# A change to a kernel

A Trainium2 kernel in raw Bass. Each change is traced through the code before it is run; then its result is given, and at the end why.

## The inputs

From the reference program:

~~~python
D_MODEL = 1024
BATCH = 1
SEQ = 512
DEPTH = 1
CHUNK = 64
HEAD_DIM = 64
SB_HEADS = 8
FOX_HEADS = 8
SB_WIDTH = SB_HEADS * HEAD_DIM
FOX_WIDTH = FOX_HEADS * HEAD_DIM
MIX_WIDTH = SB_WIDTH + FOX_WIDTH
FFN_HIDDEN = 2816
Q_BLOCK = 128
N_SUBLAYERS = 3
EPS = 1e-6
IN_COLS = 3 * SB_WIDTH + 4 * FOX_WIDTH + FOX_HEADS
kernel_name = 'hybrid_stickbreak_forgetting_macaron_block'
_drawn_inputs = setup_inputs
def setup_inputs(seed: int = 0) -> dict:
    key = jax.random.key(seed)
    ks = jax.random.split(key, 24)
    f32 = jnp.float32
    def nrm(k, shape, s):
        return jax.random.normal(k, shape, f32) * s
    def gain(k, shape):
        return 1.0 + 0.05 * jax.random.normal(k, shape, f32)
    d = D_MODEL
    return {
        'x': jax.random.normal(ks[0], (BATCH, SEQ, d), f32),
        'c': jax.random.normal(ks[1], (BATCH, d), f32),
        'w_ada': nrm(ks[2], (DEPTH, d, 3 * N_SUBLAYERS * d), 0.5 * d ** -0.5),
        'b_ada': nrm(ks[3], (DEPTH, 3 * N_SUBLAYERS * d), 0.02),
        'g_ffn1': gain(ks[4], (DEPTH, d)),
        'w_ffn1_up': nrm(ks[5], (DEPTH, d, 2 * FFN_HIDDEN), d ** -0.5),
        'w_ffn1_down': nrm(ks[6], (DEPTH, FFN_HIDDEN, d), FFN_HIDDEN ** -0.5),
        'g_mix': gain(ks[7], (DEPTH, d)),
        'w_in': nrm(ks[8], (DEPTH, d, IN_COLS), d ** -0.5),
        'b_forget': 2.0 + 0.5 * jax.random.normal(ks[9], (DEPTH, FOX_HEADS), f32),
        'g_fox_q': gain(ks[10], (DEPTH, HEAD_DIM)),
        'g_fox_k': gain(ks[11], (DEPTH, HEAD_DIM)),
        'g_sb_out': gain(ks[12], (DEPTH, SB_WIDTH)),
        'g_fox_out': gain(ks[13], (DEPTH, FOX_WIDTH)),
        'w_out': nrm(ks[14], (DEPTH, MIX_WIDTH, d), MIX_WIDTH ** -0.5),
        'g_ffn2': gain(ks[15], (DEPTH, d)),
        'w_ffn2_up': nrm(ks[16], (DEPTH, d, 2 * FFN_HIDDEN), d ** -0.5),
        'w_ffn2_down': nrm(ks[17], (DEPTH, FFN_HIDDEN, d), FFN_HIDDEN ** -0.5),
        'g_final': gain(ks[18], (d,)),
    }
def setup_inputs(seed=0):
    import zlib
    import numpy as np
    out = dict(_drawn_inputs(seed))
    spreads = {}
    factors = {'g_ffn1': 7.599,
     'g_mix': 3.992,
     'g_fox_q': 8.0,
     'g_fox_k': 8.0,
     'g_sb_out': 27.889,
     'g_fox_out': 42.478,
     'g_ffn2': 7.903}
    for name, (base, spread) in spreads.items():
        noise = np.random.default_rng([zlib.crc32(name.encode()), seed]).standard_normal(out[name].shape)
        drawn = base * np.exp(spread * noise) if base else spread * noise
        out[name] = __import__('jax').numpy.asarray(drawn.astype(out[name].dtype))
    for name, factor in factors.items():
        out[name] = (out[name] * factor).astype(out[name].dtype)
    return out
~~~

## The kernel

This version passes the check below. Parts that the changes do not touch are left out, as marked.

~~~python
from contextlib import ExitStack
import concourse.bass as bass
from concourse import mybir
ALU = mybir.AluOpType
ACT = mybir.ActivationFunctionType
F32 = mybir.dt.float32
F32R = mybir.dt.float32r
BF16 = mybir.dt.bfloat16
AX_X = mybir.AxisListType.X
EXP_LN_SET = "natural_log_exp_and_others"
P = 128
SEQ = 512
TB = SEQ // P
D = 1024
KC = D // P
FFN = 2816
FC = FFN // P
HD = 64
# ... lines 19 to 31 stand in the diff
N_MIX = 4 * 2 + 2 * JOBS + (JOBS - SBJ)
T_OUT = T_MIX + N_MIX
T_UP2 = T_OUT + KC
T_DOWN2 = T_UP2 + 2 * FC
N_TILES = T_DOWN2 + 2 * len(NAT_PARTS)
RAW = 4
SPLIT = 2
UNITS = (
# ... lines 40 to 47 left out
def chunks():
# ... lines 49 to 56 left out
    assert tile == T_MIX + N_MIX
# ... lines 58 to 63 stand in the diff
    array = {"proj": 12, "scores": 4, "values": 4, "turn": 2}
    spent, since = [0], {}
# ... lines 66 to 70 left out
    def move(force=False):
        if not chains or (chains[0][0][0] == "stat" and not force and spent[0] - since["chain"] < LAG):
            return
        stage = chains[0].pop(0)
# ... lines 75 to 81 left out
    def tick(force=False):
# ... lines 83 to 91 left out
    queue = [(c, part, half) for c, chunk in enumerate(CHUNKS)
             for part in range(2 if chunk[0] == "v" else 1) for half in range(2)]
    at_start = 8
    total = len(queue)
    def unread():
        return ([c for _, c in evacs]
                + [norms[chain[0][1]][2] for chain in chains
                   if norms[chain[0][1]][2] is not None and chain[0][0] != "part"])
# ... lines 100 to 105 stand in the diff
                return False
            while any(set(banks_of(c)) & set(banks_of(x)) for x in unread()):
                tick(True)
        queue.pop(0)
        emit("proj", tile + part, c, half)
        if half == 1:
            splits.append(("split", tile + part + SPLIT))
            if kind != "v" or part == 1:
                if kind in "qk" and n >= SBJ:
                    head_norm(kind, n, c)
                else:
                    evacs.append(("evac", c))
        return True
    def made_first(j):
        return ([("evac", c) for c, chunk in enumerate(CHUNKS) if chunk[0] in "qk" and chunk[1] == j < SBJ]
                + [("part", m) for m, norm in enumerate(norms) if norm[0] in "qk" and norm[1] == j])
# ... lines 122 to 127 stand in the diff
        split()
# ... lines 129 to 131 left out
    for p, (j, u) in enumerate(units):
        before = units[p - 1] if p else None
        due = min(total, at_start + PACE * (p + 1) // 10)
        while u == 0 and any(step in made_first(j) for step in evacs + [chain[-1] for chain in chains]):
            tick(True)
        emit("scores", j, u)
# ... lines 138 to 144 stand in the diff
        if u == 1 and j:
# ... lines 146 to 175 left out
):
    ctx = ExitStack()
    with ctx:
        def sem(name):
            return ctx.enter_context(nc.semaphore(name))
# ... lines 181 to 187 left out
        def at(name, shape, dt, offset):
            return nc.alloc_sbuf_tensor_at(name, shape, dt, offset=slab_base + offset)
        def keep(name, shape, dt=F32):
            t = at(name, shape, dt, top[0])
            top[0] += size(shape, dt)
            return t
        slab_base = nc.sbuf_base - 207 * 1024
        xT = keep("xT", [P, KC, SEQ])
        w_raw = keep("w_raw", [P, RAW, WS])
        w_hi = keep("w_hi", [P, SPLIT, WS], F32R)
        w_lo = keep("w_lo", [P, SPLIT, WS], F32R)
        ident = keep("ident", [P, P])
        ident_bf = keep("ident_bf", [P, P], BF16)
        mask_strict = keep("mask_strict", [P, P], BF16)
        mask_causal = keep("mask_causal", [P, P], BF16)
        pair_mean = keep("pair_mean", [P, P])
        ones = keep("ones", [P, 1])
# ... lines 205 to 211 stand in the diff
        cond = keep("cond", [P, KC])
# ... lines 213 to 215 left out
        tmp_a = keep("tmp_a", [P, 2, SEQ])
        tmp_b = keep("tmp_b", [P, 2, SEQ])
        ssum = keep("ssum", [P, SEQ])
        rstd = keep("rstd", [P, SEQ])
        h_offset = top[0]
        h_hi = keep("h_hi", [P, KC, SEQ], F32R)
        h_lo = keep("h_lo", [P, KC, SEQ], F32R)
        region = top[0]
        hid_hi = at("hid_hi", [P, FC, SEQ], F32R, region)
        hid_lo = at("hid_lo", [P, FC, SEQ], F32R, region + FC * SEQ * 4)
        ada_w = at("ada_w", [P, 2, KC, P], F32, region + 2 * FC * SEQ * 4)
# ... lines 227 to 232 stand in the diff
        diag = at("diag", [P, KC, P], F32, h_offset + (TB + 2) * D * 4)
# ... lines 234 to 248 left out
        wf_hi = at("wf_hi", [P, KC, P], F32R, beyond)
        wf_lo = at("wf_lo", [P, KC, P], F32R, beyond + 3 * SEQ * 4)
# ... lines 251 to 256 stand in the diff
        ada_in = [sem("ada_loaded0"), sem("ada_loaded1")]
        gfin_in = sem("gfin_in")
        consts = sem("consts")
        w_hi_done, w_lo_done, w_used = sem("w_hi_done"), sem("w_lo_done"), sem("w_used")
        vec_turned, vec_cols = sem("vec_turned"), sem("vec_cols")
        cond_ready = sem("cond_ready")
        x_turned = sem("x_turned")
# ... lines 264 to 271 stand in the diff
        wf_split, wf_split_hi, f_logit, f_act, f_dve = (
            sem("wf_split"), sem("wf_split_hi"), sem("f_logit"), sem("f_act"), sem("f_dve"))
        chunk_hi, qk_ready, v_ready = (
            sem("chunk_hi"), sem("qk_ready"), sem("v_ready"))
# ... lines 276 to 287 left out
        out_acc, gacc_done, diag_done, row_done, row_copied = (
            sem("out_acc"), sem("gacc_done"), sem("diag_done"), sem("row_done"), sem("row_copied"))
# ... lines 290 to 297 left out
        ada_v = w_ada.rearrange("o (k p) n -> (o p) k n", p=P)
        def col(row, n=1):
            return vcol[:, row:row + n]
        R_BADA, R_G = 0, (NADA, NADA + KC, NADA + 2 * KC)
        R_GO = NADA + 3 * KC
        R_C = R_GO + JOBS
        R_GQ, R_GK = R_C + KC, R_C + KC + 1
        def tile8(buf, slot, k=KC):
            return buf[:, slot, 0:WS].rearrange("p (k n) -> p k n", k=KC)[:, 0:k, :]
# ... lines 307 to 310 left out
        def turned(u):
# ... lines 312 to 314 left out
                return [(u // 3, slice(2, 9, 3), slice(0, 3)), (u // 3, slice(0, 1), slice(3, 4))]
# ... lines 316 to 321 stand in the diff
            what, n, _, _ = CHUNKS[ci]
# ... lines 323 to 344 left out
        def _(pool):
            g = nc.gpsimd
            made = [0]
            def link(ins):
                made[0] += 1
                ins.then_inc(consts, 1)
                pool.wait_ge(consts, made[0])
# ... lines 352 to 373 stand in the diff
                g.memset(part.bitcast(F32), 0.0).then_inc(mix_zero, 1)
                pool.wait_ge(mix_zero, n + 1)
        @block.sync
        def _(sp):
            def load_w(t, slot, dst, src, first=False):
                if not first:
                    sp.wait_ge(w_lo_done, t - RAW + 1)
                sp.dma_start(dst, src).then_inc(w_in_sem[slot], 16)
            def load_up(ffn, base, f, j, first=False):
# ... lines 383 to 392 stand in the diff
                                   (g_ffn2, R_G[2], KC), (g_sb_out, R_GO, SBJ), (g_fox_out, R_GO + SBJ, SBJ),
                                   (c, R_C, KC)):
                sp.dma_start(vecs[row:row + rows, :], src.rearrange("o (r p) -> (o r) p", p=P)).then_inc(vec_in, 16)
                n += 1
            for src, row in ((g_fox_q, R_GQ), (g_fox_k, R_GK)):
                for h in range(2):
# ... lines 399 to 424 stand in the diff
                        t = T_DOWN1 + 3 * j + part
# ... lines 426 to 458 left out
        def _(pe):
            mm = nc.tensor.matmul
            def three(dst, wh, wl, xh, xl, start, stop, skip=False):
                mm(dst, wh, xh, start=start, stop=False, skip_group_check=skip)
                mm(dst, wh, xl, start=False, stop=False, skip_group_check=skip)
# ... lines 464 to 511 stand in the diff
                        pe.wait_ge(hid_f32, hid0 + f - 1)
                    for k in range(KC):
                        last = three(bank[2 * half + j][:], tile8(w_hi, half)[:, k, :], tile8(w_lo, half)[:, k, :],
# ... lines 515 to 528 stand in the diff
                    n = 4 * i + j
                    pe.wait_ge(x_upd, n + KC - 1)
                    for part, (k0, nk) in enumerate(DOWN_PARTS):
                        t = T_DOWN1 + 3 * j + part
                        split_ready(12 * i + t)
                        for k in range(nk):
                            last = three(bank[j % 2][:], tile8(w_hi, t % 2)[:, k, :], tile8(w_lo, t % 2)[:, k, :],
                                         hid_hi[:, k0 + k, :], hid_lo[:, k0 + k, :],
                                         part == 0 and k == 0, k0 + k == FC - 1)
# ... lines 538 to 545 stand in the diff
                pe.wait_ge(h_done, KC + k + 1)
# ... lines 547 to 651 left out
            with pe.Fori(0, KC // 4) as i:
                for j in range(4):
                    n = 4 * i + j
                    pe.wait_ge(x_upd, n + 2 * KC - 1)
                    split_ready(n + T_OUT)
                    for k in range(KC):
                        last = three(bank[j % 2][:], tile8(w_hi, j % 2)[:, k, :], tile8(w_lo, j % 2)[:, k, :],
# ... lines 659 to 665 stand in the diff
                last = mm(bank[4 + k // 4][:, (k % 4) * P:(k % 4 + 1) * P], ones[:, 0:1].broadcast_to([P, P]),
# ... lines 667 to 692 left out
        def _(act):
            a = nc.scalar.activation
            def split_hi(t, slot=None, raw=None, gate_used=True):
                s = t % SPLIT if slot is None else slot
                r = t % RAW if raw is None else raw
                act.wait_ge(w_in_sem[r], turns(t, r))
                if gate_used:
                    act.wait_ge(*(tile_used(t - SPLIT) if isinstance(t, int) else (w_used, t - SPLIT + 1)))
                a(w_hi[:, s, :], w_raw[:, r, :], ACT.Copy).then_inc(w_hi_done, 1)
# ... lines 702 to 708 stand in the diff
            for k in range(KC):
                act.wait_ge(x_turned, k + 1)
# ... lines 711 to 744 stand in the diff
                    split_hi(t + SPLIT, half, (2 * j + half + SPLIT) % RAW)
# ... lines 746 to 758 stand in the diff
            ffn_up(T_UP1, 0, True)
            with act.Fori(0, 2) as i:
                for j in range(4):
                    for part in range(3):
                        t = T_DOWN1 + 3 * j + part
# ... lines 764 to 776 stand in the diff
            f_z, f_e = ssum[0:JOBS, :], nrm[0:JOBS, :]
            a(f_z, bank[5][0:JOBS, :], ACT.Identity, bias=b_f[:]).then_inc(f_act, 1)
# ... lines 779 to 896 left out
            with act.Fori(0, KC // 4) as i:
                for j in range(4):
# ... lines 899 to 905 stand in the diff
# ... lines 906 to 938 left out
        def _(dve):
            v = nc.vector
            def split_lo(t, slot=None, raw=None):
                s = t % SPLIT if slot is None else slot
                r = t % RAW if raw is None else raw
                dve.wait_ge(w_hi_done, t + 1)
                v.tensor_tensor(w_lo[:, s, :], w_raw[:, r, :], w_hi[:, s, :].bitcast(F32), ALU.subtract)\
                    .then_inc(w_lo_done, 1)
            def add_square(n, j):
# ... lines 948 to 1038 stand in the diff
                    for part in range(3):
# ... lines 1040 to 1044 left out
                    dve.wait_ge(w_used, 12 * i + T_DOWN1 + 3 * j + 3)
                    v.scalar_tensor_tensor(xT[:, bass.ds(n, 1), :], bank[j % 2][:].rearrange("p (o s) -> p o s", o=1),
# ... lines 1047 to 1055 stand in the diff
            f_z, f_e = ssum[0:JOBS, :], nrm[0:JOBS, :]
# ... lines 1057 to 1065 left out
            for step in STEPS:
# ... lines 1067 to 1174 left out
                elif kind == "unload":
# ... lines 1176 to 1178 left out
                    for h, dst, src in turned(u):
                        last = v.tensor_tensor(pt_lo[:, h, dst, :], blocks(bank[4 + unit % 2], src),
# ... lines 1181 to 1189 stand in the diff
                    split_lo(n + T_OUT + SPLIT, j % SPLIT, (j + SPLIT) % RAW)
                    dve.wait_ge(w_used, n + T_OUT + 1)
                    v.scalar_tensor_tensor(xT[:, bass.ds(n, 1), :], bank[j % 2][:].rearrange("p (o s) -> p o s", o=1),
# ... lines 1193 to 1201 stand in the diff
            v.tensor_scalar(gate[:], ada[:, g2:g2 + KC], 0.5, None, ALU.mult).then_inc(scaled, 1)
            dve.wait_ge(scaled, 1)
            dve.wait_ge(w_used, T_DOWN2)
# ... lines 1205 to 1255 left out
~~~

## The check

Each version is built for the chip and then run in the instruction-level simulator with its race detector on. The run must end, and the outputs must be finite and agree with the reference within bounds. A version can fail by a data race, a semaphore race, a deadlock, NaN or inf, wrong values, a read of memory that it has not written, or a refusal by the build. The simulator fills memory that was never written with NaN and refuses most reads of bytes that still belong to an earlier tile. The race detector takes semaphore waits and drains, with what follows from them, as order. Queue order serves between TensorE's matmuls and transposes, except in the row-tile case below; on another engine it does not order a compute instruction's write after an earlier compute instruction's read, whatever the distance. It also counts as data races, when nothing orders them, two engines on one PSUM bank and 32-partition quadrant, reads included; two matmuls from different row tiles of one tiling mode into one bank and quadrant; and two Pool instructions in which different Q7 cores both read or both write the same 16 partitions, the cores being counted from each operand's start partition. A wait on an engine's compute instruction covers its earlier compute instructions. Most reads of SBUF or PSUM bytes last written under another tensor's name are refused, padding included.

## Change 1, to the kernel above

~~~diff
--- before.py
+++ after.py
@@ -19,13 +19,15 @@
 JOBS = 8
 SBJ = 4
 EPS = 1e-6
-N_CONSTS = 17
+N_IDENT, N_CONSTS = 2, 15
 NEG = -(2.0 ** 126)
 WS = 1024
 DOWN_PARTS = ((0, 8), (8, 8), (16, 6))
 NAT_PARTS = ((0, 2), (2, 2), (4, 1), (5, 1)) + tuple((k, 2) for k in range(6, 22, 2))
 NADA = 9 * KC
 ADA0 = 2 * KC
+ADA_ROLE = "GDP" * 5 + "G"
+ADA_SUMS = [p for p in range(ADA0) if ADA_ROLE[p] != "P"]
 T_UP1 = 0
 T_DOWN1 = T_UP1 + 2 * FC
 T_MIX = T_DOWN1 + 3 * KC
@@ -58,6 +60,7 @@
     return out
 CHUNKS = chunks()
 PACE = 14
+BEHIND = 3
 LAG = 6
 def mixer_steps():
     steps, norms, chains, evacs, splits = [], [], [], [], []
@@ -100,6 +103,8 @@
     def proj(force=True):
         c, part, half = queue[0]
         kind, n, _, tile = CHUNKS[c]
+        if half == 0 and not force and spent[0] - since.get(("tile", tile + part), -LAG) < LAG:
+            return False
         if part == half == 0:
             if not force and (any(set(banks_of(c)) & set(banks_of(x)) for x in unread())
                               or any(spent[0] - since.get(b, -LAG) < LAG for b in banks_of(c))):
@@ -122,6 +127,7 @@
     def split():
         for step in splits:
             emit(*step)
+            since["tile", step[1]] = spent[0]
         splits.clear()
     for _ in range(at_start):
         proj()
@@ -138,7 +144,7 @@
         emit("prep", j, u)
         move()
         if total - len(queue) < due:
-            proj()
+            proj(total - len(queue) < due - BEHIND)
         decays = u == 4 and SBJ <= j + 1 < JOBS
         if decays:
             emit("decay", j + 1, 0)
@@ -205,7 +211,6 @@
         rowsel_f = keep("rowsel_f", [HD, JOBS])
         rowsel = keep("rowsel", [HD, JOBS], F32R)
         vcol = keep("vcol", [P, P])
-        ada_raw = keep("ada_raw", [P, NADA])
         ada = keep("ada", [P, NADA])
         amp = keep("amp", [P, KC])
         gate = keep("gate", [P, KC])
@@ -227,6 +232,10 @@
         ada_acc = at("ada_acc", [P, 2, P], F32, region + 2 * FC * SEQ * 4 + 2 * D * 4)
         x_nat = at("x_nat", [P, TB, D], F32, region)
         vecs = at("vecs", [P, P], F32, region + TB * D * 4)
+        ada_first = at("ada_first", [P, ADA0 - 4, KC, P], F32, region + TB * D * 4 + 512)
+        w2_hi = at("w2_hi", [P, SPLIT, WS], F32R, region + TB * D * 4 + 512 + (ADA0 - 4) * D * 4)
+        w2_lo = at("w2_lo", [P, SPLIT, WS], F32R, region + TB * D * 4 + 512 + (ADA0 - 2) * D * 4)
+        assert TB * D * 4 + 512 + ADA0 * D * 4 <= 2 * FC * SEQ * 4
         x2_nat = at("x2_nat", [P, TB, D], F32, h_offset)
         gate_row = at("gate_row", [P, D], F32, h_offset + TB * D * 4)
         gfin_row = at("gfin_row", [P, D], F32, h_offset + (TB + 1) * D * 4)
@@ -251,6 +260,11 @@
         wf_raw = at("wf_raw", [P, KC, JOBS], F32, beyond + 5 * SEQ * 4)
         assert top[0] <= 207 * 1024 and region + 2 * FC * SEQ * 4 + 2 * D * 4 + P * 8 <= 207 * 1024, top
         bank = [ctx.enter_context(nc.psum_tensor(f"bank{i}", [P, SEQ], F32)) for i in range(8)]
+        wf_zero = sem("wf_zero")
+        ada_first_in = [sem(f"ada_first_in{p}") for p in range(ADA0)]
+        amp_done = sem("amp_done")
+        sq_summed, rowsel_done = sem("sq_summed"), sem("rowsel_done")
+        ada_prod_dve, ada_prod_pool = sem("ada_prod_dve"), sem("ada_prod_pool")
         vec_zero, vec_in, fbias_in, wf_in = sem("vec_zero"), sem("vec_in"), sem("fbias_in"), sem("wf_in")
         x_in = [sem("x_in0"), sem("x_in1")]
         w_in_sem = [sem(f"w_loaded{i}") for i in range(RAW)]
@@ -264,8 +278,7 @@
         x_upd, sq_done, sq_added = sem("x_upd"), sem("sq_done"), sem("sq_added")
         sum_done, ln_done, rstd_done = sem("sum_done"), sem("ln_done"), sem("rstd_done")
         xn_done, h_full, h_hi_done, h_done = sem("xn_done"), sem("h_full"), sem("h_hi_done"), sem("h_done")
-        ada_prod, ada_red, ada_col, ada_out, coef, coef_dve = (
-            sem("ada_prod"), sem("ada_red"), sem("ada_col"), sem("ada_out"), sem("coef"), sem("coef_dve"))
+        ada_red, ada_col, ada_out, coef = sem("ada_red"), sem("ada_col"), sem("ada_out"), sem("coef")
         silu_done, hid_f32, hid_hi_done, hid_done = (
             sem("silu_done"), sem("hid_f32"), sem("hid_hi_done"), sem("hid_done"))
         mix_zero = sem("mix_zero")
@@ -316,6 +329,13 @@
             return [(0, slice(1, 5, 3), slice(0, 2)), (1, slice(1, 5, 3), slice(2, 4))]
         def blocks(b, which):
             return b[:].rearrange("p (b n) -> p b n", n=P)[:, which, :]
+        def stage(p):
+            return ada_first[:, p - 2, :, :] if 2 <= p < ADA0 - 2 else ada_w[:, p % 2, :, :]
+        def prods(role, p):
+            return ADA_ROLE[:p + 1].count(role)
+        def by_cond(engine, tile):
+            return engine.tensor_tensor(tile, tile, cond[:].rearrange("p (k o) -> p k o", o=1)
+                                        .broadcast_to([P, KC, P]), ALU.mult)
         def norm_of(what, j):
             return [n for n, e in enumerate(NORMS) if e[0:2] == (what, j)][0]
         def chunk_read(ci):
@@ -352,22 +372,39 @@
             def select(buf, compare, fill, base, width):
                 link(g.affine_select(out=buf[:], in_=buf[:], compare_op=compare, fill=fill, base=base,
                                      pattern=[[-1, width]], channel_multiplier=1))
-            g.memset(vecs[:], 0.0).then_inc(vec_zero, 1)
-            pool.wait_ge(vec_zero, 1)
-            for buf in (ident, ident_bf, mask_strict, mask_causal, pair_mean, rowsel_f):
+            link(g.memset(ident[:], 0.0))
+            select(ident, ALU.not_equal, 1.0, 0, P)
+            for buf in (ident_bf, mask_strict, mask_causal, pair_mean, rowsel_f):
                 link(g.memset(buf[:], 0.0))
             link(g.memset(ones[:], 1.0))
-            for buf in (ident, ident_bf):
-                select(buf, ALU.not_equal, 1.0, 0, P)
+            select(ident_bf, ALU.not_equal, 1.0, 0, P)
             select(mask_strict, ALU.is_gt, NEG, 0, P)
             select(mask_causal, ALU.is_ge, NEG, 0, P)
             for h in range(2):
                 link(g.memset(pair_mean[h * HD:(h + 1) * HD, h * HD:(h + 1) * HD], 1.0 / HD))
             for base in (0, -32):
                 select(rowsel_f, ALU.not_equal, 1.0, base, JOBS)
-            for buf in (wf_hi, wf_lo):
-                link(g.memset(buf[:].bitcast(F32), 0.0))
             assert made[0] == N_CONSTS
+            pool.wait_ge(cond_ready, 1)
+            for p in range(ADA0):
+                if ADA_ROLE[p] == "G":
+                    pool.wait_ge(ada_first_in[p], 16)
+                    by_cond(g, stage(p)).then_inc(ada_prod_pool, 1)
+                    pool.wait_ge(ada_prod_pool, prods("G", p))
+                if p in (4, 6, 10, 12):
+                    t = (4, 6, 10, 12).index(p)
+                    pool.wait_ge(w_hi_done, t + 1)
+                    hi, lo = (w_hi, w_lo) if t < SPLIT else (w2_hi, w2_lo)
+                    g.tensor_tensor(lo[:, t % SPLIT, :], w_raw[:, t, :], hi[:, t % SPLIT, :].bitcast(F32),
+                                    ALU.subtract).then_inc(w_lo_done, 1)
+                    pool.wait_ge(w_lo_done, t + 1)
+            def ada_tile(n, slot):
+                pool.wait_ge(ada_in[slot], 8 * n + 16 - 8 * slot - 8 * ADA0)
+                by_cond(g, ada_w[:, slot, :, :]).then_inc(ada_prod_pool, 1)
+                pool.wait_ge(ada_prod_pool, n + 1 - ADA0 + ADA_ROLE.count("G"))
+            with pool.Fori(0, (NADA - ADA0) // 2) as i:
+                for slot in range(2):
+                    ada_tile(2 * i + ADA0 + slot, slot)
             pool.wait_ge(w_used, T_MIX)
             for n, part in enumerate((v_hi[:, :, :, 1, :], v_lo[:, :, :, 1, :], pt_hi[:, :, ZERO_BLOCK, :],
                                       pt_lo[:, :, ZERO_BLOCK, :], f_cum[:])):
@@ -383,10 +420,19 @@
                 for half in range(2):
                     load_w(base + 2 * f + half, 2 * j + half, tile8(w_raw, 2 * j + half),
                            up_v[ffn][:, :, bass.ds(f * P + half * FFN, P)], first)
-            def load_ada(a, slot, first=False):
-                if not first:
-                    sp.wait_ge(ada_red, a - 1)
+            def load_ada(a, slot):
+                sp.wait_ge(ada_red, a - ADA0 + len(ADA_SUMS) - 1)
                 sp.dma_start(ada_w[:, slot, :, :], ada_v[:, :, bass.ds(a * P, P)]).then_inc(ada_in[slot], 16)
+            def load_ada_first(p):
+                if p >= ADA0 - 2:
+                    sp.wait_ge(ada_red, p - ADA0 + 3)
+                a = p // 2 + KC * (p % 2)
+                sp.dma_start(stage(p), ada_v[:, :, a * P:(a + 1) * P]).then_inc(ada_first_in[p], 16)
+            def load_x(half):
+                sp.dma_start(x_nat[:, :, half * 512:(half + 1) * 512],
+                             x.rearrange("o (t p) d -> (o p) t d", p=P)[:, :, half * 512:(half + 1) * 512])\
+                  .then_inc(x_in[half], 16)
+            load_x(0)
             sp.wait_ge(vec_zero, 1)
             n = 0
             for src, row, rows in ((b_ada, R_BADA, NADA), (g_ffn1, R_G[0], KC), (g_mix, R_G[1], KC),
@@ -399,26 +445,23 @@
                     sp.dma_start(vecs[row:row + 1, h * HD:(h + 1) * HD], src).then_inc(vec_in, 16)
                     n += 1
             assert n == 11
+            load_x(1)
+            for p in range(ADA0):
+                load_ada_first(p)
+                if p in (3, 7):
+                    load_up(0, T_UP1, p // 4, p // 4, True)
             sp.dma_start(b_f[:], b_forget.rearrange("o h -> h o")).then_inc(fbias_in, 16)
             sp.dma_start(wf_raw[:], in_v[:, :, 7 * 512:7 * 512 + JOBS]).then_inc(wf_in, 16)
-            for half in range(2):
-                sp.dma_start(x_nat[:, :, half * 512:(half + 1) * 512],
-                             x.rearrange("o (t p) d -> (o p) t d", p=P)[:, :, half * 512:(half + 1) * 512])\
-                  .then_inc(x_in[half], 16)
-            for a in range(2):
-                load_ada(a, a, True)
-            for j in range(2):
-                load_up(0, T_UP1, j, j, True)
-            with sp.Fori(1, ADA0 // 2) as i:
-                for s in range(2):
-                    load_ada(2 * i + s, s)
-            for s in range(4):
-                load_ada(ADA0 + s, s % 2)
+            sp.wait_ge(ada_col, ADA0 - 1)
+            for s in range(2):
+                load_ada(ADA0 + s, s)
             with sp.Fori(1, FC // 2) as i:
                 for j in range(2):
                     load_up(0, T_UP1, 2 * i + j, j)
                     for s in range(2):
-                        load_ada(ADA0 + 4 * i + 2 * j + s, s)
+                        load_ada(ADA0 + 4 * i + 2 * j + s - 2, s)
+            for s in range(2):
+                load_ada(ADA0 + 2 * FC + s - 2, s)
             with sp.Fori(0, 2) as i:
                 for j in range(4):
                     for part, (k0, nk) in enumerate(DOWN_PARTS):
@@ -464,48 +507,62 @@
                 return mm(dst, wl, xh, start=False, stop=stop, skip_group_check=skip)
             def split_ready(t):
                 pe.wait_ge(w_lo_done, t + 1)
+            pe.wait_ge(consts, N_IDENT)
+            pe.wait_ge(vec_in, 16 * 11)
+            nc.tensor.transpose(bank[7][:, 0:P], vecs[:], ident[:]).then_inc(vec_turned, 1)
             pe.wait_ge(consts, N_CONSTS)
-            pe.wait_ge(vec_in, 16 * 11)
-            nc.tensor.transpose(bank[6][:, 0:P], vecs[:], ident[:]).then_inc(vec_turned, 1)
+            for k in range(KC + 1):
+                if k < KC:
+                    if k % 4 == 0:
+                        pe.wait_ge(x_in[k // 4], 16)
+                    if k >= 2:
+                        pe.wait_ge(x_upd, k - 1)
+                    for t in range(TB):
+                        last = nc.tensor.transpose(bank[k % 2][:, t * P:(t + 1) * P],
+                                                   x_nat[:, t, k * P:(k + 1) * P], ident[:])
+                    last.then_inc(x_turned, 1)
+                if k:
+                    pe.wait_ge(sq_done, k)
+                    mm(bank[6][:], ones[:, 0:1].broadcast_to([P, P]), tmp_a[:, (k - 1) % 2, :], start=k == 1,
+                       stop=k == KC).then_inc(sq_summed, 1)
+            def sum_squares(s):
+                pe.wait_ge(sq_added, (KC + 1) * s)
+                mm(bank[6][:], ones[:, 0:1].broadcast_to([P, P]), ssum[:], start=True, stop=True).then_inc(sum_done, 1)
+            def ada_column_first(p):
+                b = bank[4 + (p // 2) % 2][:, p % 2:p % 2 + 1]
+                if p >= 4 and p % 2 == 0:
+                    pe.wait_ge(ada_out, p - 2)
+                if ADA_ROLE[p] == "P":
+                    pe.wait_ge(ada_first_in[p], 16)
+                    for k in range(KC):
+                        last = mm(b, stage(p)[:, k, :], cond[:, k:k + 1], start=k == 0, stop=k == KC - 1)
+                else:
+                    n = ADA_SUMS.index(p)
+                    pe.wait_ge(ada_red, n + 1)
+                    last = mm(b, ada_acc[:, n % 2, :], ones[:], start=True, stop=True)
+                last.then_inc(ada_col, 1)
+            def ada_column(a, slot, bank_read=True):
+                pe.wait_ge(ada_red, a + len(ADA_SUMS) - ADA0 + 1)
+                if bank_read:
+                    pe.wait_ge(ada_out, a - 1)
+                mm(bank[4 + slot][:, 0:1], ada_acc[:, (slot + len(ADA_SUMS)) % 2, :], ones[:], start=True, stop=True)\
+                    .then_inc(ada_col, 1)
+            pe.wait_ge(cond_ready, 1)
+            for p in range(8):
+                ada_column_first(p)
+            split_ready(3)
             for k in range(KC):
-                if k % 4 == 0:
-                    pe.wait_ge(x_in[k // 4], 16)
-                if k >= 2:
-                    pe.wait_ge(x_upd, k - 1)
-                for t in range(TB):
-                    last = nc.tensor.transpose(bank[k % 2][:, t * P:(t + 1) * P], x_nat[:, t, k * P:(k + 1) * P],
-                                               ident[:])
-                last.then_inc(x_turned, 1)
-            def sum_squares(s):
-                pe.wait_ge(sq_added, KC * (s + 1))
-                if s == 0:
-                    pe.wait_ge(vec_cols, 1)
-                mm(bank[6][:], ones[:, 0:1].broadcast_to([P, P]), ssum[:], start=True, stop=True).then_inc(sum_done, 1)
-            def ada_column(a, slot, first=False):
-                pe.wait_ge(ada_red, a + 1)
-                if not first:
-                    pe.wait_ge(ada_out, a - 1)
-                mm(bank[4 + slot][:, 0:1], ada_acc[:, slot, :], ones[:], start=True, stop=True).then_inc(ada_col, 1)
-            sum_squares(0)
-            for a in range(2):
-                ada_column(a, a, True)
-            with pe.Fori(1, ADA0 // 2) as i:
-                for s in range(2):
-                    ada_column(2 * i + s, s)
-            def up_pair(base, f, j, hid0, h0, with_ada, first):
-                if first and j == 0:
-                    split_ready(base + 1)
-                    for k in range(KC):
-                        pe.wait_ge(h_done, h0 + k + 1)
-                        for half in range(2):
-                            last = three(bank[2 * half][:], tile8(w_hi, half)[:, k, :], tile8(w_lo, half)[:, k, :],
-                                         h_hi[:, k, :], h_lo[:, k, :], k == 0, k == KC - 1)
-                            if k == KC - 1:
-                                last.then_inc(w_used, 1)
-                    if with_ada:
-                        for s in range(2):
-                            ada_column(ADA0 + s, s)
-                    return
+                if k >= 1 and 2 * k + 7 < ADA0:
+                    ada_column_first(2 * k + 6)
+                    ada_column_first(2 * k + 7)
+                pe.wait_ge(h_done, k + 1)
+                for n in range(4):
+                    hi, lo = (w_hi, w_lo) if n < SPLIT else (w2_hi, w2_lo)
+                    last = three(bank[2 * (n % 2) + n // 2][:], tile8(hi, n % 2)[:, k, :], tile8(lo, n % 2)[:, k, :],
+                                 h_hi[:, k, :], h_lo[:, k, :], k == 0, k == KC - 1)
+                    if k == KC - 1:
+                        last.then_inc(w_used, 1)
+            def up_pair(base, f, j, hid0, with_ada, first=False):
                 for half in range(2):
                     split_ready(base + 2 * f + half)
                     if half == 0 and not first:
@@ -515,14 +572,12 @@
                                      h_hi[:, k, :], h_lo[:, k, :], k == 0, k == KC - 1)
                     last.then_inc(w_used, 1)
                     if with_ada:
-                        ada_column(ADA0 + 2 * f + half, half)
-            def ffn_up(base, hid0, h0, with_ada):
+                        ada_column(ADA0 + 2 * f + half - 1, 1 - half)
+            for s in range(3):
+                ada_column(ADA0 + s, s % 2)
+            with pe.Fori(1, FC // 2) as i:
                 for j in range(2):
-                    up_pair(base, j, j, hid0, h0, with_ada, True)
-                with pe.Fori(1, FC // 2) as i:
-                    for j in range(2):
-                        up_pair(base, 2 * i + j, j, hid0, h0, with_ada, False)
-            ffn_up(T_UP1, 0, 0, True)
+                    up_pair(T_UP1, 2 * i + j, j, 0, True)
             pe.wait_ge(hid_done, FC)
             with pe.Fori(0, 2) as i:
                 for j in range(4):
@@ -538,8 +593,9 @@
                         last.then_inc(w_used, 1)
                         if (3 * j + part) % 2 == 0:
                             a = (3 * j + part) // 2
-                            ada_column(6 * i + ADA0 + 2 * FC + a, a % 2)
+                            ada_column(6 * i + ADA0 + 2 * FC + a - 1, (a - 1) % 2)
             sum_squares(1)
+            ada_column(NADA - 1, 1)
             pe.wait_ge(wf_split, 1)
             pe.wait_ge(ada_out, NADA)
             for k in range(KC):
@@ -659,7 +715,18 @@
                                      o_hi[:, k, :], o_lo[:, k, :], k == 0, k == KC - 1)
                     last.then_inc(w_used, 1)
             sum_squares(2)
-            ffn_up(T_UP2, FC, 2 * KC, False)
+            split_ready(T_UP2 + 1)
+            for k in range(KC):
+                pe.wait_ge(h_done, 2 * KC + k + 1)
+                for half in range(2):
+                    last = three(bank[2 * half][:], tile8(w_hi, half)[:, k, :], tile8(w_lo, half)[:, k, :],
+                                 h_hi[:, k, :], h_lo[:, k, :], k == 0, k == KC - 1)
+                    if k == KC - 1:
+                        last.then_inc(w_used, 1)
+            up_pair(T_UP2, 1, 1, FC, False, True)
+            with pe.Fori(1, FC // 2) as i:
+                for j in range(2):
+                    up_pair(T_UP2, 2 * i + j, j, FC, False)
             pe.wait_ge(hid_done, 2 * FC)
             pe.wait_ge(diag_done, KC)
             for k in range(KC):
@@ -702,7 +769,7 @@
             def turns(t, r):
                 return 4 * t + 16 - 4 * r
             act.wait_ge(vec_turned, 1)
-            a(vcol[:], bank[6][:, 0:P], ACT.Copy).then_inc(vec_cols, 1)
+            a(vcol[:], bank[7][:, 0:P], ACT.Copy).then_inc(vec_cols, 1)
             act.wait_ge(vec_cols, 1)
             a(cond[:], col(R_C, KC), ACT.Silu).then_inc(cond_ready, 1)
             nc.scalar.preload_act_table_set(EXP_LN_SET)
@@ -711,34 +778,55 @@
                 a(xT[:, k, :], bank[k % 2][:], ACT.Copy).then_inc(x_upd, 1)
                 act.wait_ge(x_upd, k + 1)
                 if k >= 2:
-                    act.wait_ge(sq_added, k - 1)
+                    act.wait_ge(sq_summed, k - 1)
                 a(tmp_a[:, k % 2, :], xT[:, k, :], ACT.Square).then_inc(sq_done, 1)
             def make_rstd(s):
-                act.wait_ge(sum_done, s + 1)
+                if s:
+                    act.wait_ge(sum_done, s)
+                else:
+                    act.wait_ge(sq_summed, KC)
                 a(rstd[:], bank[6][:], ACT.Ln, bias=EPS, scale=1.0 / D).then_inc(ln_done, 1)
                 act.wait_ge(ln_done, s + 1)
                 a(rstd[:], rstd[:], ACT.Exp, scale=-0.5).then_inc(rstd_done, 1)
+            def make_h_chunk(s, k):
+                n = KC * s + k
+                act.wait_ge(xn_done, n + 1)
+                if k >= 2:
+                    act.wait_ge(h_done, n - 1)
+                a(tmp_b[:, k % 2, :], tmp_a[:, k % 2, :], ACT.Identity, scale=amp[:, k:k + 1],
+                  bias=ada[:, 3 * KC * s + k:3 * KC * s + k + 1]).then_inc(h_full, 1)
+                act.wait_ge(h_full, n + 1)
+                a(h_hi[:, k, :], tmp_b[:, k % 2, :], ACT.Copy).then_inc(h_hi_done, 1)
             def make_h(s):
-                act.wait_ge(coef, s + 1)
+                act.wait_ge(coef, s)
                 for k in range(KC):
-                    n = KC * s + k
-                    act.wait_ge(xn_done, n + 1)
-                    if k >= 2:
-                        act.wait_ge(h_done, n - 1)
-                    a(tmp_b[:, k % 2, :], tmp_a[:, k % 2, :], ACT.Identity, scale=amp[:, k:k + 1],
-                      bias=ada[:, 3 * KC * s + k:3 * KC * s + k + 1]).then_inc(h_full, 1)
-                    act.wait_ge(h_full, n + 1)
-                    a(h_hi[:, k, :], tmp_b[:, k % 2, :], ACT.Copy).then_inc(h_hi_done, 1)
-            def ada_copy(n, slot):
+                    make_h_chunk(s, k)
+            def ada_bias(n, slot):
                 act.wait_ge(ada_col, n + 1)
-                a(ada_raw[:, bass.ds(n, 1)], bank[4 + slot][:, 0:1], ACT.Copy).then_inc(ada_out, 1)
+                a(ada[:, bass.ds(n, 1)], bank[4 + slot][:, 0:1], ACT.Identity,
+                  bias=vcol[:, bass.ds(n, 1)]).then_inc(ada_out, 1)
+            def ada_bias_first(k):
+                act.wait_ge(ada_col, 2 * k + 2)
+                for half in range(2):
+                    n = KC * half + k
+                    a(ada[:, n:n + 1], bank[4 + k % 2][:, half:half + 1], ACT.Identity,
+                      bias=col(R_BADA + n)).then_inc(ada_out, 1)
+                act.wait_ge(ada_out, 2 * k + 2)
+                a(amp[:, k:k + 1], ada[:, KC + k:KC + k + 1], ACT.Identity, scale=col(R_G[0] + k),
+                  bias=col(R_G[0] + k)).then_inc(amp_done, 1)
+                act.wait_ge(amp_done, k + 1)
+            def split_first(t):
+                act.wait_ge(w_in_sem[t], 16)
+                hi = w_hi if t < SPLIT else w2_hi
+                a(hi[:, t % SPLIT, :], w_raw[:, t, :], ACT.Copy).then_inc(w_hi_done, 1)
             make_rstd(0)
-            for t in range(2):
-                split_hi(t, gate_used=False)
-            with act.Fori(0, ADA0 // 2) as i:
-                for s in range(2):
-                    ada_copy(2 * i + s, s)
-            make_h(0)
+            split_first(0)
+            split_first(1)
+            for k in range(KC):
+                ada_bias_first(k)
+                make_h_chunk(0, k)
+                if k in (0, 1):
+                    split_first(k + 2)
             def up_chunk(base, f, j, hid0, with_ada):
                 for half in range(2):
                     t = base + 2 * f + half
@@ -746,13 +834,26 @@
                     if half == 0:
                         a(tmp_a[:, j, :], bank[j][:], ACT.Silu).then_inc(silu_done, 1)
                     if with_ada:
-                        ada_copy(ADA0 + 2 * f + half, half)
+                        ada_bias(ADA0 + 2 * f + half - 1, 1 - half)
+                hidden_high(f, j, hid0)
+            def hidden_high(f, j, hid0):
                 act.wait_ge(hid_f32, hid0 + f + 1)
                 a(hid_hi[:, bass.ds(f, 1), :], tmp_b[:, j:j + 1, :], ACT.Copy).then_inc(hid_hi_done, 1)
             def ffn_up(base, hid0, with_ada):
                 nc.scalar.preload_act_table_set("silu_and_others")
-                for j in range(2):
-                    up_chunk(base, j, j, hid0, with_ada)
+                if with_ada:
+                    for j in range(2):
+                        split_hi(base + 2 * SPLIT + j)
+                        if j == 1:
+                            act.wait_ge(w_used, base + 3)
+                        a(tmp_a[:, j, :], bank[j][:], ACT.Silu).then_inc(silu_done, 1)
+                    for j in range(2):
+                        hidden_high(j, j, 0)
+                    for s in range(3):
+                        ada_bias(ADA0 + s, s % 2)
+                else:
+                    for j in range(2):
+                        up_chunk(base, j, j, hid0, with_ada)
                 with act.Fori(1, FC // 2) as i:
                     for j in range(2):
                         up_chunk(base, 2 * i + j, j, hid0, with_ada)
@@ -764,13 +865,14 @@
                         split_hi(12 * i + t + SPLIT, (t + SPLIT) % SPLIT, (t + SPLIT) % RAW)
                         if (3 * j + part) % 2 == 0:
                             m = (3 * j + part) // 2
-                            ada_copy(6 * i + ADA0 + 2 * FC + m, m % 2)
+                            ada_bias(6 * i + ADA0 + 2 * FC + m - 1, (m - 1) % 2)
                     n = 4 * i + j
                     act.wait_ge(x_upd, n + KC + 1)
-                    act.wait_ge(sq_added, n + KC - 1)
+                    act.wait_ge(sq_added, n + 1)
                     a(tmp_a[:, j % 2:j % 2 + 1, :], xT[:, bass.ds(n, 1), :], ACT.Square).then_inc(sq_done, 1)
             nc.scalar.preload_act_table_set(EXP_LN_SET)
             make_rstd(1)
+            ada_bias(NADA - 1, 1)
             make_h(1)
             act.wait_ge(f_logit, 1)
             act.wait_ge(fbias_in, 16)
@@ -899,7 +1001,7 @@
                     split_hi(4 * i + j + T_OUT + SPLIT, j % SPLIT, (j + SPLIT) % RAW)
                     n = 4 * i + j
                     act.wait_ge(x_upd, n + 2 * KC + 1)
-                    act.wait_ge(sq_added, n + 2 * KC - 1)
+                    act.wait_ge(sq_added, n + KC + 2)
                     a(tmp_a[:, j % 2:j % 2 + 1, :], xT[:, bass.ds(n, 1), :], ACT.Square).then_inc(sq_done, 1)
             make_rstd(2)
             make_h(2)
@@ -948,91 +1050,108 @@
                 dve.wait_ge(sq_done, n + 1)
                 dve.wait_ge(sq_added, n)
                 v.tensor_tensor(ssum[:], ssum[:], tmp_a[:, j % 2, :], ALU.add).then_inc(sq_added, 1)
+            v.memset(vecs[:], 0.0).then_inc(vec_zero, 1)
+            for buf in (wf_hi, wf_lo):
+                v.memset(buf[:].bitcast(F32), 0.0).then_inc(wf_zero, 1)
             dve.wait_ge(consts, N_CONSTS)
-            v.tensor_copy(rowsel[:], rowsel_f[:]).then_inc(coef_dve, 1)
-            dve.wait_ge(sq_done, 1)
-            v.tensor_copy(ssum[:], tmp_a[:, 0, :]).then_inc(sq_added, 1)
-            for k in range(1, KC):
-                add_square(k, k)
-            def ada_tile(n, slot, first=False):
-                dve.wait_ge(ada_in[slot], 8 * n + 16 - 8 * slot)
-                v.tensor_tensor(ada_w[:, slot, :, :], ada_w[:, slot, :, :],
-                                cond[:].rearrange("p (k o) -> p k o", o=1).broadcast_to([P, KC, P]), ALU.mult)\
-                    .then_inc(ada_prod, 1)
-                dve.wait_ge(ada_prod, n + 1)
-                if not first:
-                    dve.wait_ge(ada_col, n - 1)
-                v.tensor_reduce(ada_acc[:, slot, :], ada_w[:, slot, :, :].rearrange("p k n -> p n k"), AX_X, ALU.add)\
+            v.tensor_copy(rowsel[:], rowsel_f[:]).then_inc(rowsel_done, 1)
+            def reduce_tile(n, tile):
+                return v.tensor_reduce(ada_acc[:, n % 2, :], tile.rearrange("p k n -> p n k"), AX_X, ALU.add)\
                     .then_inc(ada_red, 1)
-            dve.wait_ge(cond_ready, 1)
-            for n in range(2):
-                ada_tile(n, n, True)
-            for t in range(2):
-                split_lo(t)
-            with dve.Fori(1, ADA0 // 2) as i:
-                for s in range(2):
-                    ada_tile(2 * i + s, s)
-            def coefficients(s, lo, hi):
+            def ada_first_tile(p):
+                if ADA_ROLE[p] == "P":
+                    return
+                if ADA_ROLE[p] == "D":
+                    dve.wait_ge(ada_first_in[p], 16)
+                    by_cond(v, stage(p)).then_inc(ada_prod_dve, 1)
+                    dve.wait_ge(ada_prod_dve, prods("D", p))
+                else:
+                    dve.wait_ge(ada_prod_pool, prods("G", p))
+                n = ADA_SUMS.index(p)
+                if n >= 2:
+                    dve.wait_ge(ada_col, ADA_SUMS[n - 2] + 1)
+                reduce_tile(n, stage(p))
+            def ada_tile(n, slot):
+                dve.wait_ge(ada_prod_pool, n + 1 - ADA0 + ADA_ROLE.count("G"))
+                dve.wait_ge(ada_col, n - 1)
+                reduce_tile(slot + len(ADA_SUMS), ada_w[:, slot, :, :])
+            def coefficients(s, hi):
                 dve.wait_ge(ada_out, hi)
-                v.tensor_tensor(ada[:, lo:hi], ada_raw[:, lo:hi], col(R_BADA + lo, hi - lo), ALU.add)\
-                    .then_inc(coef_dve, 1)
-                dve.wait_ge(coef_dve, 2 + s)
-                if s:
-                    dve.wait_ge(h_full, KC * s)
+                dve.wait_ge(h_full, KC * s)
                 v.scalar_tensor_tensor(amp[:], ada[:, (3 * s + 1) * KC:(3 * s + 2) * KC], 1.0, col(R_G[s], KC),
                                        ALU.add, ALU.mult).then_inc(coef, 1)
+            def x_normed(s, k):
+                n = KC * s + k
+                if k >= 2:
+                    dve.wait_ge(h_full, n - 1)
+                v.tensor_tensor(tmp_a[:, k % 2, :], xT[:, k, :], rstd[:], ALU.mult).then_inc(xn_done, 1)
             def normed(s):
                 dve.wait_ge(rstd_done, s + 1)
                 for k in range(KC):
-                    n = KC * s + k
-                    if k >= 2:
-                        dve.wait_ge(h_full, n - 1)
-                    v.tensor_tensor(tmp_a[:, k % 2, :], xT[:, k, :], rstd[:], ALU.mult).then_inc(xn_done, 1)
+                    x_normed(s, k)
                     if k:
-                        h_low(n - 1)
+                        h_low(KC * s + k - 1)
                 h_low(KC * s + KC - 1)
             def h_low(n):
                 k = n % KC
                 dve.wait_ge(h_hi_done, n + 1)
                 v.tensor_tensor(h_lo[:, k, :], tmp_b[:, k % 2, :], h_hi[:, k, :].bitcast(F32), ALU.subtract)\
                     .then_inc(h_done, 1)
-            coefficients(0, 0, ADA0)
-            normed(0)
-            for half in range(2):
-                ada_tile(ADA0 + half, half)
-            def up_chunk(base, f, j, hid0, with_ada, first, ada_done=False):
-                for half in range(2):
-                    if with_ada and not ada_done:
-                        ada_tile(ADA0 + 2 * f + half, half)
-                    split_lo(base + 2 * f + half + SPLIT, half, (2 * j + half + SPLIT) % RAW)
+            dve.wait_ge(cond_ready, 1)
+            for p in range(8):
+                ada_first_tile(p)
+            dve.wait_ge(rstd_done, 1)
+            for k in range(KC):
+                x_normed(0, k)
+                if 2 * k + 9 < ADA0:
+                    ada_first_tile(2 * k + 8)
+                    ada_first_tile(2 * k + 9)
+                h_low(k)
+            def hidden(base, f, j, hid0, first):
                 dve.wait_ge(silu_done, hid0 + f + 1)
                 dve.wait_ge(w_used, base + 2 * f + 2)
                 if not first:
                     dve.wait_ge(hid_done, hid0 + f - 1)
                 v.tensor_tensor(tmp_b[:, j, :], tmp_a[:, j, :], bank[2 + j][:], ALU.mult).then_inc(hid_f32, 1)
+            def hidden_low(f, j, hid0):
                 dve.wait_ge(hid_hi_done, hid0 + f + 1)
                 v.tensor_tensor(hid_lo[:, bass.ds(f, 1), :], tmp_b[:, j:j + 1, :],
                                 hid_hi[:, bass.ds(f, 1), :].bitcast(F32), ALU.subtract).then_inc(hid_done, 1)
+            def up_chunk(base, f, j, hid0, with_ada, first):
+                for half in range(2):
+                    if with_ada:
+                        ada_tile(ADA0 + 2 * f + half, half)
+                    split_lo(base + 2 * f + half + SPLIT, half, (2 * j + half + SPLIT) % RAW)
+                hidden(base, f, j, hid0, first)
+                hidden_low(f, j, hid0)
             def ffn_up(base, hid0, with_ada):
-                for j in range(2):
-                    up_chunk(base, j, j, hid0, with_ada, True, j == 0)
+                if with_ada:
+                    for j in range(2):
+                        split_lo(base + 2 * SPLIT + j)
+                    for j in range(2):
+                        hidden(base, j, j, hid0, True)
+                    for j in range(2):
+                        hidden_low(j, j, hid0)
+                    for s in range(4):
+                        ada_tile(ADA0 + s, s % 2)
+                else:
+                    for j in range(2):
+                        up_chunk(base, j, j, hid0, with_ada, True)
                 with dve.Fori(1, FC // 2) as i:
                     for j in range(2):
                         up_chunk(base, 2 * i + j, j, hid0, with_ada, False)
             ffn_up(T_UP1, 0, True)
             dve.wait_ge(wf_in, 16)
+            dve.wait_ge(wf_zero, 2)
             v.tensor_copy(wf_hi[:, :, 0:JOBS], wf_raw[:]).then_inc(wf_split_hi, 1)
             dve.wait_ge(wf_split_hi, 1)
             v.tensor_tensor(wf_lo[:, :, 0:JOBS], wf_raw[:], wf_hi[:, :, 0:JOBS].bitcast(F32), ALU.subtract)\
                 .then_inc(wf_split, 1)
             g0 = 2 * KC
             dve.wait_ge(ada_out, g0 + KC)
-            v.tensor_tensor(ada[:, g0:g0 + KC], ada_raw[:, g0:g0 + KC], col(R_BADA + g0, KC), ALU.add)\
-                .then_inc(gacc_done, 1)
+            v.tensor_scalar(gate[:], ada[:, g0:g0 + KC], 0.5, None, ALU.mult).then_inc(gacc_done, 1)
+            v.memset(ssum[:], 0.0).then_inc(sq_added, 1)
             dve.wait_ge(gacc_done, 1)
-            v.tensor_scalar(gate[:], ada[:, g0:g0 + KC], 0.5, None, ALU.mult).then_inc(gacc_done, 1)
-            v.memset(ssum[:], 0.0).then_inc(gacc_done, 1)
-            dve.wait_ge(gacc_done, 3)
             with dve.Fori(0, 2) as i:
                 for j in range(4):
                     n = 4 * i + j
@@ -1047,9 +1166,9 @@
                                            gate[:, bass.ds(n, 1)], xT[:, bass.ds(n, 1), :], ALU.mult, ALU.add)\
                         .then_inc(x_upd, 1)
                     dve.wait_ge(sq_done, n + KC + 1)
-                    dve.wait_ge(sq_added, n + KC)
+                    dve.wait_ge(sq_added, n + 1)
                     v.tensor_tensor(ssum[:], ssum[:], tmp_a[:, j % 2, :], ALU.add).then_inc(sq_added, 1)
-            coefficients(1, 3 * KC, 6 * KC)
+            coefficients(1, 6 * KC)
             normed(1)
             dve.wait_ge(mix_zero, 5)
             dve.wait_ge(f_act, 4)
@@ -1181,9 +1300,9 @@
                                                pt_hi[:, h, dst, :].bitcast(F32), ALU.subtract)
                     last.then_inc(pt_ready, 1)
             g1 = 5 * KC
-            v.memset(ssum[:], 0.0).then_inc(gacc_done, 1)
+            v.memset(ssum[:], 0.0).then_inc(sq_added, 1)
             v.tensor_copy(gate[:], ada[:, g1:g1 + KC]).then_inc(gacc_done, 1)
-            dve.wait_ge(gacc_done, 5)
+            dve.wait_ge(gacc_done, 2)
             with dve.Fori(0, KC // 4) as i:
                 for j in range(4):
                     n = 4 * i + j
@@ -1193,9 +1312,9 @@
                                            gate[:, bass.ds(n, 1)], xT[:, bass.ds(n, 1), :], ALU.mult, ALU.add)\
                         .then_inc(x_upd, 1)
                     dve.wait_ge(sq_done, n + 2 * KC + 1)
-                    dve.wait_ge(sq_added, n + 2 * KC)
+                    dve.wait_ge(sq_added, n + KC + 2)
                     v.tensor_tensor(ssum[:], ssum[:], tmp_a[:, j % 2, :], ALU.add).then_inc(sq_added, 1)
-            coefficients(2, 6 * KC, 9 * KC)
+            coefficients(2, 9 * KC)
             normed(2)
             ffn_up(T_UP2, FC, False)
             g2 = 8 * KC
~~~

### Trace

1. The hunks, in order.
 - Constants: `N_IDENT, N_CONSTS = 2, 15`, `ADA_ROLE`, `ADA_SUMS`, `BEHIND`.
 - Mixer scheduler: a tile-lag test, and unforced `proj`.
 - Buffers: `ada_raw` goes; `ada_first`, `w2_hi`, `w2_lo` overlay the hid area.
 - Semaphores: `ada_first_in`, `amp_done`, `sq_summed`, `ada_prod_dve`, `ada_prod_pool`, `wf_zero`, `rowsel_done`.
 - Pool: fewer memsets, ada products, four weight splits.
 - SP: load order. PE: squares summed in bank 6, vector transpose in bank 7, two ada columns per bank 4/5, first four up tiles together.
 - ACT: bias applied in the PSUM read, per-chunk `amp`. DVE: `vecs` and `wf` memsets, reductions, new `sq_added` counts.

2. Constants. Links: ident memset and select (2), five memsets (7), ones (8), ident_bf (9), two masks (11), two pair_mean (13), two rowsel (15). The assert holds, and PE's wait for 2 covers `ident`. `vecs` is cleared by DVE, which gives `vec_zero` before SP's row loads. `wf_hi`/`wf_lo` are cleared by DVE, and `wf_zero` 2 precedes the copy.

3. Space. `ada_first` spans 16896..66048 from region, `w2_hi` to 74240, `w2_lo` to 82432; the limit is 90112. Does a hidden write meet a live reader? `hid_lo[0..1]` at 45056..49152 lies on tiles p=8,9. DVE writes them after `w_used` 2 and `hid_hi_done`; PE's columns 8 and 9 precede that, and column 9 waited on the reduce. `hid_lo` reaches `w2_hi` only at f=10, far past `w_used` 4. `hid_hi[0]` falls on `x_nat`, already transposed. Closed.

4. Tile staging. Roles are G D P repeated, so sums = [0,1,3,4,6,7,9,10,12,13,15], 11 entries. p=0,1,14,15 use `ada_w`. Load p=14 waits `ada_red` 1, p=15 waits 2: both old tiles are reduced. Load a=16 waits `ada_col` 15 (PE's direct read of p=14) and `ada_red` 10; a=17 waits 11, the reduce of p=15. Later loads wait a-6, exactly tile a-2's reduce. `ada_in` gives 16, 16, 32 for n=16, 17, 18. Products: n=16 waits 7, six G plus one.

5. Can the start deadlock? DVE tile 7 waits `ada_col` 5, PE p=4 waits `ada_out` 2, ACT's chunk 0 waits `ada_col` 2: free. PE p=6 waits `ada_out` 4, after ACT's `make_h_chunk(0,0)`, which needs `xn_done` 1; DVE gives it after tile 7. Tile 9 waits `ada_col` 7, PE p=6. Pool's split t=2 waits `w_hi_done` 3 after chunk 0, and t=3 waits 4 after chunk 1. Chunk 1 needs `x_normed(0,1)`, past tile 9, whose product Pool issues before either wait.

6. Later chunks. PE passes `split_ready(3)`. Tile 12 waits `ada_col` 10, columns 8, 9 at PE k=1, needing `ada_out` 6 from ACT k=2's start. Tile 13 waits 11: column 10 at k=2 needs `ada_out` 8, ACT k=3, which needs `xn_done` 3 and `h_done` 1, both earlier on DVE. Tile 15 waits 13: column 12 needs `ada_out` 10, ACT k=4, needing `xn_done` 4. Column 14 needs `ada_out` 12, ACT k=5, needing `xn_done` 5 after tile 15. No cycle.

7. PSUM. Pair k sits in bank 4+k%2. PE rewrites it only after `ada_out` p-2, the read of pair k-2, and ACT reads after both columns. A second start clears bits, not data, as the Trainium skill's PSUM page states, so column 0 survives. Banks 0,2 and 1,3 take f=0 and f=1; the read sides wait `w_used` 2, 3, 4. f=2 waits `hid_f32` 1, which follows silu 0.

8. Squares. PE sums `tmp_a` with start at k=1 and stop at 8; ACT's third square waits `sq_summed` 1. Bank 6 is next written after `sq_added` 9, which follows the ACT Ln through `sq_done`. Counts: memset 1, eight adds make 9, memset 10, adds 18; `sum_squares` waits 9 and 18. Adds wait n+1 and n+10. ACT's n+1 demands add n-1, which DVE issues before `x_upd` n. No hang. `gacc_done` becomes 1 and 2, as waited.

9. Weight splits. `w_lo_done` 1..4 come from Pool, then DVE adds from t=4. DVE's wait on `w_hi_done` 5 follows ACT's gate on `w_used`, itself after `w_lo_done` 4 on PE, so the producers are ordered. `tile_used` is in a part left out; the register form of the gate is `t - SPLIT + 1`.

10. Steady state. Tile 16 reduces into acc 1, last index 9 (column 14), and waits 15; tile 17 into acc 0 waits 16. PE columns 16, 17, 18, then 19 at f=2 with slot 1, up to 58; down runs 59..70; then `ada_column(NADA-1, 1)` waits `ada_red` 67 = 11 + 56. ACT follows the same order, with slots 1-half and (m-1)%2. DVE at f=2 waits `ada_col` 19 and 20; column 19 follows tile 4, already split. Values: `amp` = g·ada + g, shift from columns 0..7, as before.

11. What followed column 71's move? Pool's zero writes to `v_hi`, `v_lo`, `pt_hi`, `pt_lo`, `f_cum` wait only `w_used` T_MIX = 68. Formerly column 71 preceded tile 67's increment, so the reduce of tile 71 was covered. Now PE at index 10 waits for tile 70 only, and tile 67's split is issued on DVE at index 9. The reduce of `ada_w` slot 1, region+94208..98304, is therefore not ordered before those memsets. Whether they share bytes depends on offsets in lines left out; `wf_hi` at `beyond` must clear the ada area, but the v and pt offsets are not printed. Possible, not established. Other mixer work follows PE's `ada_out` NADA.

12. Scheduler. `proj` may now decline, until it falls more than `BEHIND` = 3 behind `due`. Whether the queue empties before the last jobs' scores rests on chunk and unit lists left out. Each unit spends matrix time, so a lag of 6 tends to pass by the next unit. Nothing printed shows a stranded chunk.

13. Operands. Pool's products and subtracts touch SBUF only and start at partition 0, with its own wait after each. The ACT bias `vcol[:, bass.ds(n, 1)]` is a [P, 1] pointer, the form the Trainium skill allows.

14. Weighing: no certain fault appears. The riskiest access is Pool's zeroing against the tile 71 reduce, which only separate bytes would close; after it comes the looser projection schedule. The early region's riskiest read, p=14 from `ada_w`, closes with `sp.wait_ge(ada_col, ADA0 - 1)`. The forecast is a pass, with a data race as the main alternative.

Verdict before the run: it passes the check (chance of passing: 66 in 100).

### Result

The version passed the check.

## Why change 1 passed

A near version deadlocked:

~~~text
DeadlockException: Deadlock detected!
simulate(): machine quiescent with 8 timeline(s) still parked — deadlock:
  Core 0: ACT waits for SP, SP waits for DVE, DVE waits for ACT.
  The program has branches, so an instruction said to be still to come may never run.
  Core 0: ACT is stuck at I-4259 (EventSemaphore, just before kernel.py:766): w_loaded0 (Sem128) is 16 and must be >= 32. SP I-286 (DMACopy, kernel.py:418) would add 16, but comes 6 instructions after I-267, where SP is stuck; 15 more instructions would add to it.
[cut]
~~~

From that version to this one:

~~~diff
--- before.py
+++ after.py
@@ -454,11 +454,13 @@
             sp.dma_start(wf_raw[:], in_v[:, :, 7 * 512:7 * 512 + JOBS]).then_inc(wf_in, 16)
             sp.wait_ge(ada_col, ADA0 - 1)
-            for s in range(4):
-                load_ada(ADA0 + s, s % 2)
+            for s in range(2):
+                load_ada(ADA0 + s, s)
             with sp.Fori(1, FC // 2) as i:
                 for j in range(2):
                     load_up(0, T_UP1, 2 * i + j, j)
                     for s in range(2):
-                        load_ada(ADA0 + 4 * i + 2 * j + s, s)
+                        load_ada(ADA0 + 4 * i + 2 * j + s - 2, s)
+            for s in range(2):
+                load_ada(ADA0 + 2 * FC + s - 2, s)
             with sp.Fori(0, 2) as i:
                 for j in range(4):
~~~

The place most easily broken is the order of SP's loads. `load_ada(a)` first runs `sp.wait_ge(ada_red, a - ADA0 + len(ADA_SUMS) - 1)`, which is a wait for a - 6. The opening sixteen columns give only 11 reductions. So a = 16 and a = 17 wait for 10 and 11, while a = 18 waits for 12, the reduction of tile 16.

On DVE that reduction stands after `split_lo(base + 2 * SPLIT + j)` and `hidden`. `split_lo(4)` needs `w_hi_done` 5 from ACT. ACT's `split_hi(4)` needs `turns(4, 0)` = 32 on `w_loaded0`, and that load is `load_up` of chunk 2.

The near version asked for a = 18 before `load_up`. Its message fits: ACT waits for SP with `w_loaded0` at 16, "must be >= 32", SP waits for DVE, and DVE waits for ACT. SP's own wait is not printed; likely it is `ada_red` 12.

Here `for s in range(2):` stops at 17. Tiles 4 and 5 are loaded next, and the loop's `- 2` then asks for 18 and 19, whose waits (12, 13) DVE can meet. Chunk 3 follows, with 20 and 21 waiting for 14 and 15. The final two loads take 58 and 59. The rule comes from the code's waits and each engine's program order.

On a chip. No chip run of this version is shown, and a pass in the simulator leaves that open.

The trace in hindsight. The forecast was right, but no step tested the order that the near version broke. Step 4 gives the correct thresholds ("Later loads wait a-6") without asking whether SP reaches the weight loads first; steps 5 and 6 clear the opening columns only.

Step 10 has one false figure: "last index 9 (column 14)". `ADA_SUMS[9]` is 13, so it is column 13, complete at `ada_col` 14; the wait for 15 still covers it.

Step 9 leaned on the left-out `tile_used`. Step 11's doubt about Pool's zeroing against tile 71's reduction and step 12's doubt about a stranded chunk both rested on left-out lines. The pass settles both for the checker, without showing which line or offset does it.

To carry over. When a kernel's prefetch order changes, compare the count each load on the queue waits for with the increments that can occur before the later loads on that queue arrive. Here the first threshold above the 11 opening reductions had to come after the weights that the next reduction depends on.
